# A change to a kernel

A Trainium2 kernel in Tile for eight cores. Each change is traced through the code before it is run; then its result is given, and at the end why.

## The inputs

From the reference program:

~~~python
D_MODEL = 1024
BATCH = 1
SEQ = 2048
DEPTH = 1
D_INNER = 2 * D_MODEL
GLA_WIDTH = D_INNER // 2
MLSTM_WIDTH = D_INNER - GLA_WIDTH
GLA_HEADS = 4
GLA_KEY_WIDTH = GLA_WIDTH // 2
GLA_DK = GLA_KEY_WIDTH // GLA_HEADS
GLA_DV = GLA_WIDTH // GLA_HEADS
GLA_GATE_RANK = 16
GLA_GATE_TAU = 16.0
MLSTM_HEADS = 4
MLSTM_DH = MLSTM_WIDTH // MLSTM_HEADS
QKV_BLOCK = 4
QKV_NBLOCKS = MLSTM_WIDTH // QKV_BLOCK
CONV_WIDTH = 4
CHUNK = 64
EPS = 1e-6
SPLIT_SIZES = (GLA_KEY_WIDTH, GLA_KEY_WIDTH, GLA_WIDTH, GLA_WIDTH, GLA_GATE_RANK, MLSTM_WIDTH, MLSTM_WIDTH)
PROJ_WIDTH = sum(SPLIT_SIZES)
kernel_name = "hymba_style_gla_mlstm_hybrid"
_first_inputs = setup_float32
_narrow_inputs = setup_float32
~~~

The reference program's inputs, by name, type and shape, before any split over the cores:

~~~text
x: bfloat16 [1, 2048, 1024]
norm_g: bfloat16 [1024]
w_in: bfloat16 [1024, 5136]
w_gla_gate_up: bfloat16 [16, 512]
b_gla_gate: bfloat16 [512]
gla_norm_g: bfloat16 [4, 256]
conv_w: bfloat16 [4, 1024]
conv_b: bfloat16 [1024]
w_q_m: bfloat16 [256, 4, 4]
w_k_m: bfloat16 [256, 4, 4]
w_v_m: bfloat16 [256, 4, 4]
w_igate: bfloat16 [3072, 4]
b_igate: bfloat16 [4]
w_fgate: bfloat16 [3072, 4]
b_fgate: bfloat16 [4]
mlstm_norm_g: bfloat16 [4, 256]
mlstm_skip: bfloat16 [1024]
w_out: bfloat16 [2048, 1024]
final_norm_g: bfloat16 [1024]
~~~

## The kernel

This version passes the check below. Parts that the changes do not touch are left out, as marked.

~~~python
import contextlib
import numpy as np
import concourse.bass as bass
import concourse.tile as tile
from concourse import mybir
from concourse.libnrt import (
    PhysicalAddress,
    get_dma_mask_from_physical,
    logical_to_physical_core_id,
)
BF = mybir.dt.bfloat16
F32 = mybir.dt.float32
I32 = mybir.dt.int32
ACT = mybir.ActivationFunctionType
OP = mybir.AluOpType
POOL = mybir.EngineType.Pool
GROUPS = [list(range(8))]
T = 1024
NT = 8
EPS = 1e-6
def input_shard_spec():
    return {}
def _const_tables():
    j = np.arange(128)[:, None]
    i = np.arange(128)[None, :]
    ident = (j == i).astype(np.float32)
    tri = (j <= i).astype(np.float32)
    pbias = np.where(j <= i, 0.0, 1e30).astype(np.float32)
    blk = (j // 4 == i // 4).astype(np.float32)
    ones = np.ones((128, 128), np.float32)
    cmask = np.full((128, 16), -1e30, np.float32)
# ... lines 32 to 34 left out
    sel7 = np.zeros((128, 128), np.float32)
    sel7[7, :] = 1.0
    common = np.concatenate([ident, blk, tri, pbias, ones, cmask, sel7], axis=1)
    half = np.zeros((2, 128, 9), np.float32)
# ... lines 39 to 43 left out
def kernel(tc: tile.TileContext, ins: dict, outs: list) -> None:
# ... lines 45 to 53 left out
    v, s, g, pe, sy = nc.vector, nc.scalar, nc.gpsimd, nc.tensor, nc.sync
    st = contextlib.ExitStack()
    with st:
        P = st.enter_context(tc.sbuf_pool(name="persist", bufs=1))
        W = st.enter_context(tc.sbuf_pool(name="work", bufs=2))
        J = st.enter_context(tc.sbuf_pool(name="junkp", bufs=1))
        F4 = st.enter_context(tc.sbuf_pool(name="f4", bufs=4))
        T2 = st.enter_context(tc.sbuf_pool(name="t2", bufs=6))
        X4 = st.enter_context(tc.sbuf_pool(name="x4", bufs=4))
# ... lines 63 to 67 left out
        def fill(dt=F32):
            return PB.tile([128, 512 if dt == F32 else 1024], dt, tag="fill", name="fill")
        grecv = P.tile([128, 8, 16], F32, name="grecv")
        recvS = P.tile([128, 770], BF, name="recvS")
        orecv = [P.tile([128, 2, 8, 64], BF, name=f"orecv{r}") for r in range(4)]
        xp = [X4.tile([128, 2, 1024], BF, tag="x4", name=f"x{i}") for i in range(4)]
        uT = P.tile([128, 8, T], BF, name="uT")
        wbuf = P.tile([128, 8192], BF, name="wbuf")
        yrecv = [wbuf[:].rearrange("p (r d) -> p r d", r=8), uT[:]]
        cc = st.enter_context(
            tc.collective(
                replica_groups=GROUPS,
                shared_outs=[grecv[:], recvS[:]] + [o[:] for o in orecv] + [wbuf[:], uT[:]],
# ... lines 81 to 84 left out
        sy.dma_start(out=xp[0][:, 0:1, :], in_=xv[:, 0:1, :])
        sy.dma_start(out=xp[0][:, 1:2, :], in_=xv[:, 1:2, :])
        sy.dma_start(out=xp[1][:], in_=xv[:, 2:4, :])
# ... lines 88 to 91 left out
        halo = T2.tile([3, 1024], BF, tag="t2", name="halo")
# ... lines 93 to 95 left out
        def wload(wt, off, n):
            sy.dma_start(out=wt, in_=w_in[:, bass.ds(off, n)].rearrange("(k p) n -> p k n", p=128))
        wxm = P.tile([128, 8, 256], BF, name="wxm")
        wload(wxm[:], 3088 + h * 256, 256)
        sy.dma_start(out=xp[2][:], in_=xv[:, 4:6, :])
        sy.dma_start(out=xp[3][:], in_=xv[:, 6:8, :])
        ctab = P.tile([128, common_np.shape[1] - 256], F32, name="ctab_s")
        sy.dma_start(out=ctab[:], in_=common_d[:, 256:])
# ... lines 104 to 122 left out
        for off, n, src in [
# ... lines 124 to 127 left out
        ]:
            g.dma_start(out=vecb[:, off : off + n], in_=src)
# ... lines 130 to 136 left out
        wzg = wbuf[:, 3200:5248].rearrange("p (k n) -> p k n", k=8)
        wzm = wbuf[:, 5248:7296].rearrange("p (k n) -> p k n", k=8)
        v.memset(wbuf[:, 7296:8192], 0.0)
        wq = T2.tile([128, 8, 128], BF, tag="t2", name="wq")
# ... lines 141 to 143 left out
        wload(wzg, 2048 + h * 256, 256)
        wload(wzm, 4112 + h * 256, 256)
        wload(wq[:], h * 128, 128)
        wouts = P.tile([128, 16, 1024], BF, name="wouts")
        fg = P.tile([128, 1024], BF, name="fg")
        sy.dma_start(out=fg[:], in_=ins["final_norm_g"][:].partition_broadcast(128))
        def load_wouts():
            for q in range(4):
                sy.dma_start(out=wouts[:, q * 4 : q * 4 + 4, :],
                             in_=w_out[q * 512 : (q + 1) * 512, :].rearrange("(k p) n -> p k n", p=128))
        trif = ctab[:, 0:128]
        pbias = ctab[:, 128:256]
        onesf = ctab[:, 256:384]
        cmask = ctab[0:16, 384:400]
        sel7 = ctab[0:16, 400:528]
        idf = ident[:, 0:128]
        blkf = ident[:, 128:256]
        flag = htab[:, 0:1]
        idb = P.tile([128, 128], BF, name="idb")
        v.tensor_copy(out=idb[:], in_=idf)
        trii = trif.bitcast(I32)
        epsb = P.tile([128, 1], F32, name="epsb")
        v.memset(epsb[:], EPS)
        oneb = P.tile([128, 1], F32, name="oneb")
        v.memset(oneb[:], 1.0)
        zero1 = P.tile([128, 1], F32, name="zero1")
        v.memset(zero1[:], 0.0)
# ... lines 171 to 177 stand in the diff
        nbg = P.tile([128, 1], F32, name="nbg")
        g.tensor_scalar(out=nbg[:], in0=vecb[:, 24:25], scalar1=-1.0, scalar2=None, op0=OP.mult)
        ssq = P.tile([128, 9], F32, name="ssq")
        rstd = P.tile([128, 9], F32, name="rstd")
        hT = P.tile([128, 8, 3], BF, name="hT")
# ... lines 183 to 196 stand in the diff
                for k2 in range(4):
                    for t in range(2):
                        pe.transpose(tw[kk][:, k2 * 256 + t * 128 : k2 * 256 + (t + 1) * 128],
                                     xp[p][:, t, (kk * 4 + k2) * 128 : (kk * 4 + k2 + 1) * 128], idb[:])
            return tw
        def tr_ev(p, tw):
            for k2 in range(4):
                for kk in range(2):
                    k = kk * 4 + k2
                    dst = uT[:, k, p * 256 : (p + 1) * 256]
                    src = tw[kk][:, k2 * 256 : (k2 + 1) * 256]
                    if kk == 0:
                        s.activation(dst, src, ACT.Copy, scale=vec[:, k : k + 1])
                    else:
                        v.tensor_scalar(out=dst, in0=src, scalar1=vec[:, k : k + 1], scalar2=None, op0=OP.mult)
        rB = P.tile([128, T], F32, name="rB")
        xmT = P.tile([128, 2, 3 + T], BF, name="xmT")
        cT = P.tile([128, 2, T], BF, name="cT")
        def stats(p):
            for t in (2 * p, 2 * p + 1):
# ... lines 217 to 223 stand in the diff
                pe.matmul(bk[:, t * 128 : (t + 1) * 128],
                          rstd[:, n * 4 + t : n * 4 + t + 1].to_broadcast([128, 128]), idf, start=True, stop=True)
            s.copy(rB[:, n * 512 : (n + 1) * 512], bk[:])
        def xm_mm(n, t):
            bk = bank()
            for k in range(8):
                pe.matmul(bk[:], wxm[:, k, t * 128 : (t + 1) * 128], uT[:, k, n * 512 : (n + 1) * 512],
                          start=(k == 0), stop=(k == 7))
            return bk
# ... lines 233 to 243 stand in the diff
        t1 = transposes(1)
        tr_ev(0, t0)
        stats(0)
        tr_ev(1, t1)
        b00 = xm_mm(0, 0)
        t2 = transposes(2)
        t3 = transposes(3)
        tr_ev(2, t2)
        stats(1)
        tr_ev(3, t3)
        hb = bank(BF)
        for k in range(8):
            pe.transpose(hb[:, k * 4 : k * 4 + 3], hn[:, k * 128 : (k + 1) * 128], idb[0:3, 0:3])
        v.tensor_tensor(out=hT[:], in0=hb[:, 0:32].rearrange("p (k c) -> p k c", c=4)[:, :, 0:3],
                        in1=vec[:, 0:8].unsqueeze(2).to_broadcast([128, 8, 3]), op=OP.mult)
        b01 = xm_mm(0, 1)
# ... lines 260 to 271 left out
        vg = P.tile([128, NT, 256], BF, name="vg")
        rtok = P.tile([128, NT, 16], BF, name="rtok")
        def vr_mm(t):
            tw = fill()
# ... lines 276 to 278 left out
        def vr_ev(t, tw):
            rs_ = rstd[:, t : t + 1]
            if t % 2 == 0:
                s.activation(rtok[:, t, :], tw[:, 256:272], ACT.Copy, scale=rs_)
                s.activation(vg[:, t, :], tw[:, 0:256], ACT.Copy, scale=rs_)
            else:
                v.tensor_scalar(out=rtok[:, t, :], in0=tw[:, 256:272], scalar1=rs_, scalar2=None, op0=OP.mult)
                v.tensor_scalar(out=vg[:, t, :], in0=tw[:, 0:256], scalar1=rs_, scalar2=None, op0=OP.mult)
# ... lines 287 to 290 left out
        v.tensor_copy(out=vec[:, 8:18], in_=vecb[:, 8:18])
        dg = P.tile([128, 2, 4, 128], BF, name="dg")
        for t in range(2):
            for k in range(4):
                v.tensor_scalar(out=dg[:, t, k, :], in0=idb[:], scalar1=vec[:, 8 + t * 4 + k : 9 + t * 4 + k],
                                scalar2=None, op0=OP.mult)
# ... lines 297 to 299 left out
        for q in range(6):
            v.tensor_tensor(
                out=bd[:, q, :].rearrange("p (n e) -> p n e", e=4),
                in0=blkf.rearrange("p (n e) -> p n e", e=4),
                in1=bd4[:, q, :].unsqueeze(1).to_broadcast([128, 32, 4]), op=OP.mult)
        def conv(n, t):
            bk = bank()
            for k in range(4):
                pe.matmul(bk[:], dg[:, t, k, :], xmT[:, t, n * 512 + k : n * 512 + k + 512],
                          start=(k == 0), stop=(k == 3))
            s.activation(cT[:, t, n * 512 : (n + 1) * 512], bk[:], ACT.Silu, bias=vec[:, 16 + t : 17 + t])
        conv(0, 0)
        conv(0, 1)
        bdt_ps = fill(BF)
        for q in range(6):
            pe.transpose(bdt_ps[:, q * 128 : (q + 1) * 128], bd[:, q, :], idb[:])
        bdt = T2.tile([128, 1024], BF, tag="t2", name="bdt")
# ... lines 317 to 321 left out
        wg_ps = fill()
# ... lines 323 to 331 left out
        v.tensor_scalar(out=kq[:].rearrange("p t c -> p (t c)"), in0=wg_ps[:, 128:384], scalar1=1.0 / 16,
                        scalar2=None, op0=OP.mult)
        tw0 = vr_mm(0)
        vr_ev(0, tw0)
        tw1 = vr_mm(1)
        vr_ev(1, tw1)
        gps = bank()
        for c in range(NT):
            gsl = gps[:, c * 8 : c * 8 + 8]
            for t in range(2):
                pe.matmul(gsl, cT[:, t, c * 128 : (c + 1) * 128], wgc[:, t * 8 : t * 8 + 8], start=(t == 0), stop=False)
            for t in range(2):
                pe.matmul(gsl, xmT[:, t, 3 + c * 128 : 3 + (c + 1) * 128], wgc[:, 16 + t * 8 : 24 + t * 8],
                          start=False, stop=(t == 1))
        gpart = P.tile([128, 4, 2, 8, 2], F32, name="gpart")
        for a in range(2):
            v.tensor_copy(out=gpart[:, :, a, :, :],
                          in_=gps[:, 0:64].rearrange("p (c q e) -> p e c q", c=8, q=2))
        inc = cc.remote_dma_broadcast_einops(
# ... lines 351 to 356 stand in the diff
        v.tensor_reduce(out=gsum[:].rearrange("p a c q -> p (a c q)"),
                        in_=grecv[:].rearrange("p (e a) j -> p (a j) e", a=2),
                        axis=mybir.AxisListType.X, op=OP.add)
        ia = P.tile([128, 16], F32, name="ia")
        lm = P.tile([128, 16], F32, name="lm")
        gsv = gsum[:].rearrange("p a c q -> p (a c) q")
        v.tensor_scalar(out=lm[:], in0=gsv[:, :, 1], scalar1=bg[:, 1:2], scalar2=None, op0=OP.add)
        v.tensor_scalar(out=ia[:], in0=gsv[:, :, 0], scalar1=bg[:, 0:1], scalar2=None, op0=OP.add)
        s.activation(lm[:], lm[:], ACT.Softplus, scale=-1.0)
        v.memset(wouts[:, 0:16:4, 0:1], 0.0)
# ... lines 367 to 374 stand in the diff
                tt = t2 * 2 + t
                for c in range(2):
                    pe.matmul(bk[:, t * 256 + c * 128 : t * 256 + (c + 1) * 128],
                              xmT[:, c, 3 + tt * 128 : 3 + (tt + 1) * 128], bd[:, 4 + c, :], start=True, stop=True)
            s.copy(vm[:, t2 * 2 : t2 * 2 + 2, 0:256], bk[:].rearrange("p (t e) -> p t e", t=2))
        rps = bank(BF)
        for t in range(NT):
            pe.transpose(rps[0:16, t * 128 : (t + 1) * 128], rtok[:, t, :], idb[:])
        bps = bank()
        pe.matmul(bps[:, 0:16], trif, lm[:], start=True, stop=True)
        pe.matmul(bps[:, 16:32], onesf, lm[:], start=True, stop=True)
        rT = T2.tile([16, T], BF, tag="t2", name="rT")
        v.tensor_copy(out=rT[:], in_=rps[0:16, :])
        vm_step(0)
        vm_step(1)
        tot = P.tile([128, 16], F32, name="tot")
        v.tensor_copy(out=tot[:], in_=bps[:, 16:32])
        inc_ = P.tile([128, 16], F32, name="inc_")
        v.tensor_tensor_scan(out=inc_[:], data0=tot[:], data1=zero1[:].to_broadcast([128, 16]), initial=0.0,
                             op0=OP.add, op1=OP.add)
        Bt = P.tile([128, 16], F32, name="Bt")
        v.tensor_tensor(out=inc_[:], in0=inc_[:], in1=tot[:], op=OP.subtract)
        v.tensor_tensor(out=Bt[:], in0=bps[:, 0:16], in1=inc_[:], op=OP.add)
        gt = P.tile([128, 16], F32, name="gt")
        v.tensor_tensor(out=gt[:], in0=ia[:], in1=Bt[:], op=OP.add)
        L = F4.tile([128, T], F32, tag="f4", name="L")
        Sp = F4.tile([128, T], F32, tag="f4", name="Sp")
        for n in range(2):
            sl = slice(n * 512, (n + 1) * 512)
            zp = bank()
            pe.matmul(zp[:], wup[:], rT[:, sl], start=True, stop=True)
            s.activation(L[:, sl], zp[:], ACT.Softplus, scale=-1.0, bias=nbg[:])
        gtp = bank()
        pe.transpose(gtp[0:16, 0:128], gt[:], idf)
        kraw = T2.tile([128, T], BF, tag="t2", name="kraw")
# ... lines 410 to 418 stand in the diff
            v.tensor_tensor(out=dst[:, sl], in0=bk[:], in1=rB[:, sl], op=OP.mult)
        def F(m):
# ... lines 421 to 427 stand in the diff
                state["k"] += 1
                m -= 1
                if state["k"] == 8:
                    state["pend"].append((state["bk"], dst, n))
                    state["k"] = 0
                    state["i"] += 1
        F(8)
        cm = P.tile([16, 128], F32, name="cm")
        gT = P.tile([16, 128], F32, name="gT")
        v.tensor_copy(out=gT[:], in_=gtp[0:16, 0:128])
        v.tensor_tensor_scan(out=cm[:], data0=gT[:], data1=gT[:], initial=-1e30, op0=OP.max, op1=OP.max)
        dgm = P.tile([16, 16], F32, name="dgm")
        v.tensor_scalar(out=dgm[:], in0=idf[0:16, 0:16], scalar1=cm[:, 127:128], scalar2=None, op0=OP.mult)
        cps = bank()
        pe.matmul(cps[0:16, 0:16], onesf[0:16, 0:16], dgm[:], start=True, stop=True)
        F(4)
        def scan(n):
            sl = slice(n * 512, (n + 1) * 512)
            v.tensor_tensor_scan(out=Sp[:, sl], data0=L[:, sl], data1=zero1[:].to_broadcast([128, 512]),
                                 initial=0.0 if n == 0 else Sp[:, 511:512], op0=OP.add, op1=OP.add)
        off = P.tile([16, 16], F32, name="off")
        v.tensor_tensor(out=off[:], in0=cps[0:16, 0:16], in1=cmask, op=OP.add)
# ... lines 450 to 461 left out
        ev_one()
        scan(1)
        nM = F4.tile([128, 8, 128], F32, tag="f4", name="nM")
        for n in range(2):
            s.copy(nM[:, n * 4 : n * 4 + 4, :].rearrange("p c t -> p (c t)"), mb[n][:])
        F(8)
        mt = P.tile([128, 16], F32, name="mt")
        v.tensor_tensor(out=mt[:], in0=mtp[:, 0:16], in1=Bt[:], op=OP.subtract)
        Mp = P.tile([128, 9], F32, name="Mp")
        v.tensor_scalar(out=Mp[:, 0:1], in0=mtp[:, 16:17], scalar1=flag, scalar2=None, op0=OP.mult)
# ... lines 472 to 474 left out
        v.tensor_copy(out=rf[:, 8:9], in_=Sp[:, T - 1 : T])
        eg2 = P.tile([128, 16], F32, name="eg2")
        v.tensor_tensor(out=eg2[:, 0:8], in0=rf[:, 0:8], in1=rf[:, 1:9], op=OP.subtract)
        v.tensor_scalar(out=eg2[:, 8:16], in0=rf[:, 0:8], scalar1=-1.0, scalar2=None, op0=OP.mult)
        df = F4.tile([128, T], F32, tag="f4", name="df")
        v.tensor_tensor(out=df[:].rearrange("p (c t) -> p c t", t=128), in0=Sp3,
                        in1=rf[:, 0:8].unsqueeze(2).to_broadcast([128, 8, 128]), op=OP.subtract)
        ke = T2.tile([128, T], BF, tag="t2", name="ke")
        s.activation(ke[:], df[:], ACT.Exp, scale=1.0 / 16)
        s.activation(eg2[:], eg2[:], ACT.Exp, scale=1.0 / 16)
        eg = eg2[:, 0:8]
        injg = eg2[:, 8:16]
        v.tensor_copy(out=Mp[:, 1:9], in_=nM[:, :, 127])
        def own(name, src):
            d = P.tile([128, 8], F32, name=name + "d")
            o = P.tile([128, 8], F32, name=name)
            v.tensor_tensor(out=d[:], in0=src[:, 8:16], in1=src[:, 0:8], op=OP.subtract)
            v.scalar_tensor_tensor(out=o[:], in0=d[:], scalar=flag, in1=src[:, 0:8], op0=OP.mult, op1=OP.add)
            return o
        gow = own("gow", gt)
        mow = own("mow", mt)
# ... lines 496 to 511 stand in the diff
        ktk = T2.tile([128, T], BF, tag="t2", name="ktk")
        vm_step(2)
        vm_step(3)
        F(4)
        kps = bank(BF)
        for c in range(8):
            pe.transpose(kps[:, c * 128 : (c + 1) * 128], kg[:, c * 128 : (c + 1) * 128], idb[:])
        s.copy(ktk[:], kps[:])
        Q = P.tile([128, 2, 256], F32, name="Q")
        Rb = P.tile([128, 8, 256], BF, name="Rb")
        sendS = P.tile([128, 770], BF, name="sendS")
        C = P.tile([128, 2, 2, 257], F32, name="C")
        Cb = P.tile([128, 8, 2, 257], BF, name="Cb")
        def km_step(c):
            bk = bank()
            for d in range(2):
                pe.matmul(bk[:, d * 128 : (d + 1) * 128], cT[:, d, c * 128 : (c + 1) * 128], kq[:, d, :],
                          start=True, stop=True)
            km = W.tile([128, 256], BF, tag="km", name="km")
            s.activation(km[:], bk[:, 0:256], ACT.Copy, scale=wkx[:, c : c + 1])
            return km
        def gla_state(c):
            bk = bank()
            pe.matmul(bk[:, 0:256], ktk[:, c * 128 : (c + 1) * 128], vg[:, c, :], start=True, stop=True)
            if c == 0:
                v.tensor_copy(out=Q[:, 0, :], in_=bk[:, 0:256])
            else:
                v.scalar_tensor_tensor(out=Q[:, c % 2, :], in0=Q[:, (c - 1) % 2, :], scalar=eg[:, c - 1 : c],
                                       in1=bk[:, 0:256], op0=OP.mult, op1=OP.add)
            s.activation(Rb[:, c + 1, :] if c < 7 else sendS[:, 0:256], Q[:, c % 2, :], ACT.Copy,
                         scale=eg[:, c : c + 1])
        def ml_state(c, km):
            for d in range(2):
                bk = bank()
                pe.matmul(bk[:, 0:257], km[:, d * 128 : (d + 1) * 128], vm[:, c, :], start=True, stop=True)
                nx = (c + 1) % 2
                if c == 0:
                    v.tensor_copy(out=C[:, nx, d, :], in_=bk[:, 0:257])
                else:
                    dst = C[:, nx, d, :] if c < 7 else sendS[:, 256 + d * 257 : 256 + (d + 1) * 257]
                    v.scalar_tensor_tensor(out=dst, in0=C[:, c % 2, d, :], scalar=dec[:, c : c + 1],
                                           in1=bk[:, 0:257], op0=OP.mult, op1=OP.add)
                if c < 7:
                    if d == 0:
                        g.tensor_copy(out=Cb[:, c + 1, d, :], in_=C[:, nx, d, :])
                    else:
                        s.copy(Cb[:, c + 1, d, :], C[:, nx, d, :])
        kmT = X4.tile([128, 2, T], BF, tag="x4", name="kmT")
        def kmT_step(j):
            d, n = j // 2, j % 2
# ... lines 562 to 573 stand in the diff
                kmT_step(c)
            if len(state["pend"]) > 1 or c % 2 == 1:
# ... lines 576 to 581 stand in the diff
            pa = PhysicalAddress.from_phys(ph)
# ... lines 583 to 629 stand in the diff
                sy.dma_start(out=xres[a * 64 : (a + 1) * 64, r, :],
                             in_=x[bass.ds(pid * 64 + (a * 1024 + r * 512), 64), :])
        ini = P.tile([128, 770], BF, name="ini")
        ps1.close()
        PT = st.enter_context(tc.psum_pool(name="pt", bufs=2))
        PZ = st.enter_context(tc.psum_pool(name="pz", bufs=1))
# ... lines 636 to 642 stand in the diff
            return PZ.tile([128, 2, 128], F32, tag="sp", name="sp")
        def gla_a(pr):
            c0 = pr * 2
            sp = spair()
            for i in range(2):
                pe.matmul(sp[:, i, :], kg[:, cs(c0 + i)], qg[:, cs(c0 + i)], start=True, stop=True)
            v.copy_predicated(out=stg[:, c0 : c0 + 2, :], mask=trii.unsqueeze(1).to_broadcast([128, 2, 128]),
                              data=sp[:])
            return None
# ... lines 652 to 674 stand in the diff
            for e in range(2):
                for i in range(2):
                    pe.transpose(tp[:, (e * 2 + i) * 128 : (e * 2 + i + 1) * 128], on[:, i, e * 128 : (e + 1) * 128], idb[:])
            return tp
        def gla_c(pr, tp):
            c0 = pr * 2
            r, o2 = pr // 2, (pr % 2) * 256
            for e in range(2):
                v.scalar_tensor_tensor(out=oT[r][:, e, o2 : o2 + 256], in0=tp[:, e * 256 : (e + 1) * 256],
                                       scalar=vec[:, 22 + e : 23 + e], in1=szT[:, e, c0 * 128 : c0 * 128 + 256],
                                       op0=OP.mult, op1=OP.mult)
            if pr % 2 == 1:
                exchange(r)
        def ml_a(pr):
            c0 = pr * 2
            sp = spair()
            for i in range(2):
                for d in range(2):
                    pe.matmul(sp[:, i, :], kmT[:, d, cs(c0 + i)], cT[:, d, cs(c0 + i)], start=(d == 0), stop=(d == 1))
            sm = W.tile([128, 2, 128], BF, tag="sm", name="sm")
            v.tensor_tensor(out=sm[:], in0=sp[:], in1=Eb[:, c0 : c0 + 2, :], op=OP.mult)
# ... lines 696 to 703 stand in the diff
                omm = PO.tile([128, 512], F32, tag="o", name="om")
                pe.matmul(omm[:, 0:257], sm[:, i, :], vm[:, c, :], start=True, stop=False)
                for d in range(2):
                    if c:
                        pe.matmul(omm[:, 0:257], qw[:, d, cs(c)], Cb[:, c, d, :], start=False, stop=False)
# ... lines 709 to 725 stand in the diff
            tmp = W.tile([128, 2, 256], BF, tag="tmp", name="tmp")
            tsl = slice(c0 * 128, c0 * 128 + 256)
            for e in range(2):
                v.scalar_tensor_tensor(out=tmp[:, e, :], in0=tp[:, e * 256 : (e + 1) * 256],
                                       scalar=vec[:, 20 + e : 21 + e], in1=sc[:, e, tsl], op0=OP.mult, op1=OP.add)
            v.tensor_tensor(out=oT[2 + r][:, :, o2 : o2 + 256], in0=tmp[:], in1=szT[:, 2:4, tsl], op=OP.mult)
            if pr % 2 == 1:
                exchange(2 + r)
        def exchange(q):
            rs = cc.sems[2 + q]
# ... lines 736 to 771 stand in the diff
        def gather(r):
            yo = yout[r]
            rs = cc.sems[6 + r]
            for arm in tc.SwitchCoreId([POOL], n=512):
                rk = arm.logical % 8
                b0 = arm.logical - rk
                phs = [logical_to_physical_core_id((b0 + i) % 128, arm.node_id_4, trn_type="TRN2") for i in range(8)]
                masks = [get_dma_mask_from_physical(phs[i], phs[0]) for i in range(8)]
                if rk == 0:
                    cc.wait_inc(rs, sum(bin(m).count("1") for m in masks[1:]), acquire=[yrecv[r]])
                else:
                    pa = PhysicalAddress.from_phys(phs[0])
                    cc.remote_dma(yrecv[r][:, rk, :], yo[:], remote_sem=rs, pid=pa.pnc,
                                  routing_id=arm.pa.rid, dma_engine_mask=masks[rk])
        def own_rows(r):
            for a in range(2):
                row = a * 1024 + r * 512
                sy.dma_start(out=out[row : row + 64, :], in_=yout[r][a * 64 : (a + 1) * 64, :])
        def store(r):
            for a in range(2):
                row = a * 1024 + r * 512
# ... lines 793 to 800 stand in the diff
            sms[u] = gla_a(p) if k == "g" else ml_a(p)
# ... lines 802 to 835 stand in the diff
~~~

## The check

Each version is built for the chip and then run in the instruction-level simulator with its race detector on. The run must end, and the outputs must be finite and agree with the reference within bounds. A version can fail by a data race, a semaphore race, a deadlock, NaN or inf, wrong values, a read of memory that it has not written, or a refusal by the build. The simulator fills memory that was never written with NaN and refuses most reads of bytes that still belong to an earlier tile. Tile gives a tile its slot at its first write; tiles of one tag take their slots in the order in which the code first writes them, while other ready work may be reordered; a deadlock over slots is found when the kernel is built.

## Change 1, to the kernel above

~~~diff
--- before.py
+++ after.py
@@ -171,7 +171,7 @@
         lnq = P.tile([128, 1], F32, name="lnq")
         v.memset(lnq[:], -0.5 * float(np.log(128.0)))
         warm = P.tile([128, 1], F32, name="warm")
-        s.activation(warm[:], oneb[:], ACT.Sqrt)
+        s.activation(warm[:], oneb[:], ACT.Silu)
         vec = P.tile([128, 25], F32, name="vec")
         v.tensor_copy(out=vec[:, 0:8], in_=vecb[:, 0:8])
         g.tensor_copy(out=vec[:, 18:25], in_=vecb[:, 18:25])
@@ -183,14 +183,12 @@
         def rms_stats(dst, src, n, t):
             junk = J.tile([128, 1024], BF, tag=f"junk{t % 2}", name="junk")
             if t % 2 == 0:
-                s.activation(junk[0:n, :], src, ACT.Square, accum_out=dst)
+                s.activation(junk[0:n, :], src, ACT.Square, scale=1.0 / 32, accum_out=dst)
             else:
-                v.scalar_tensor_tensor(out=junk[0:n, :], in0=src, scalar=1.0, in1=src,
+                v.scalar_tensor_tensor(out=junk[0:n, :], in0=src, scalar=1.0 / 1024, in1=src,
                                        op0=OP.mult, op1=OP.mult, accum_out=dst)
-        def rstd_of(dst, src, inv_n, n=128):
-            i = s.activation(dst, src, ACT.Sqrt, bias=epsb[0:n, :], scale=inv_n)
-            v.reciprocal(out=dst, in_=dst)
-            return i
+        def rstd_of(dst, src):
+            g.tensor_scalar(out=dst, in0=src, scalar1=EPS, scalar2=-0.5, op0=OP.add, op1=OP.pow)
         def transposes(p):
             tw = [fill(BF), fill(BF)]
             for kk in range(2):
@@ -217,7 +215,7 @@
                 rms_stats(ssq[:, t : t + 1], xp[p][:, t % 2, :], 128, t)
         def rstds(n):
             sl = slice(n * 4, n * 4 + 4)
-            rstd_of(rstd[:, sl], ssq[:, sl], 1.0 / 1024)
+            rstd_of(rstd[:, sl], ssq[:, sl])
         def rows(n):
             bk = bank()
             for t in range(4):
@@ -233,11 +231,11 @@
         def xm_ev(n, t, bk):
             v.tensor_tensor(out=xmT[:, t, 3 + n * 512 : 3 + (n + 1) * 512], in0=bk[:],
                             in1=rB[:, n * 512 : (n + 1) * 512], op=OP.mult)
-        man = tc.manual_schedule(engines={mybir.EngineType.PE, mybir.EngineType.Activation, mybir.EngineType.DVE})
+        man = tc.manual_schedule(engines={mybir.EngineType.PE, mybir.EngineType.Activation, mybir.EngineType.DVE, POOL})
         man.__enter__()
         hn = T2.tile([3, 1024], BF, tag="t2", name="hn")
         rms_stats(ssq[0:3, 8:9], halo[:], 3, 0)
-        rstd_of(rstd[0:3, 8:9], ssq[0:3, 8:9], 1.0 / 1024, 3)
+        rstd_of(rstd[0:3, 8:9], ssq[0:3, 8:9])
         v.tensor_scalar(out=hn[:], in0=halo[:], scalar1=rstd[0:3, 8:9], scalar2=flag[0:3, :],
                         op0=OP.mult, op1=OP.mult)
         t0 = transposes(0)
@@ -351,6 +349,13 @@
             grecv[:], gpart[:].rearrange("p e a c q -> p (e a c q)"), remote_sem=cc.sems[0],
             rearrange="R p (S q) -> S p R q", sizes={"q": 16})
         cc.wait_inc(cc.sems[0], inc, acquire=[grecv[:]])
+        vm = P.tile([128, NT, 257], BF, name="vm")
+        g.memset(vm[:, :, 256:257], 1.0)
+        stg = J.tile([128, 8, 128], BF, tag="junk0", name="stg")
+        g.memset(stg[:], 0.0)
+        sc = X4.tile([128, 2, T], BF, tag="x4", name="sc")
+        for c in range(2):
+            g.tensor_scalar(out=sc[:, c, :], in0=cT[:, c, :], scalar1=vec[:, 18 + c : 19 + c], scalar2=None, op0=OP.mult)
         for t in range(2, 6):
             vr_ev(t, vr_mm(t))
         gsum = P.tile([128, 2, 8, 2], F32, name="gsum")
@@ -367,8 +372,6 @@
         load_wouts()
         for t in range(6, 8):
             vr_ev(t, vr_mm(t))
-        vm = P.tile([128, NT, 257], BF, name="vm")
-        g.memset(vm[:, :, 256:257], 1.0)
         def vm_step(t2):
             bk = fill()
             for t in (0, 1):
@@ -410,9 +413,9 @@
         qraw = T2.tile([128, T], BF, tag="t2", name="qraw")
         szT = P.tile([128, 4, T], BF, name="szT")
         items = [(wk, 0, kraw[:], n) for n in range(2)] + [(wq[:], 0, qraw[:], n) for n in range(2)]
-        for c in range(4):
-            items += [(wzg if c < 2 else wzm, (c % 2) * 128, szT[:, c, :], n) for n in range(2)]
-        state = {"i": 0, "k": 0, "bk": None, "pend": []}
+        for n in range(2):
+            items += [(wzg if c < 2 else wzm, (c % 2) * 128, szT[:, c, :], n) for c in range(4)]
+        state = {"i": 0, "k": 0, "bk": None, "pend": [], "fill": fill}
         def ev_one():
             bk, dst, n = state["pend"].pop(0)
             sl = slice(n * 512, (n + 1) * 512)
@@ -421,7 +424,7 @@
             while m > 0 and state["i"] < len(items):
                 wt, col, dst, n = items[state["i"]]
                 if state["k"] == 0:
-                    state["bk"] = fill()
+                    state["bk"] = state["fill"]()
                 k = state["k"]
                 pe.matmul(state["bk"][:], wt[:, k, col : col + 128], uT[:, k, n * 512 : (n + 1) * 512],
                           start=(k == 0), stop=(k == 7))
@@ -496,16 +499,14 @@
         mex = P.tile([128, 3, 8], F32, name="mex")
         v.tensor_tensor(out=mex[:, 0, :], in0=gow[:], in1=Mp[:, 1:9], op=OP.subtract)
         v.tensor_tensor(out=mex[:, 1, :], in0=Mp[:, 0:8], in1=Mp[:, 1:9], op=OP.subtract)
-        v.tensor_scalar(out=mex[:, 2, :], in0=mow[:], scalar1=-1.0, scalar2=None, op0=OP.mult)
+        v.tensor_scalar(out=mex[:, 2, :], in0=mow[:], scalar1=-2.0,
+                        scalar2=float(np.log(EPS)), op0=OP.mult, op1=OP.add)
         s.activation(mex[:], mex[:], ACT.Exp)
         wkx = mex[:, 0, :]
         dec = mex[:, 1, :]
         enm = mex[:, 2, :]
         wi = F4.tile([128, 8, 128], F32, tag="f4", name="wi")
         g.tensor_tensor(out=wi[:], in0=nM[:], in1=Mp[:, 0:8].unsqueeze(2).to_broadcast([128, 8, 128]), op=OP.subtract)
-        sc = X4.tile([128, 2, T], BF, tag="x4", name="sc")
-        for c in range(2):
-            g.tensor_scalar(out=sc[:, c, :], in0=cT[:, c, :], scalar1=vec[:, 18 + c : 19 + c], scalar2=None, op0=OP.mult)
         ev_one()
         kg = P.tile([128, T], BF, name="kg")
         v.tensor_tensor(out=kg[:], in0=kraw[:], in1=ke[:], op=OP.mult)
@@ -562,12 +563,43 @@
             tw = bank()
             pe.matmul(tw[:], kq[:, d, :], cT[:, d, n * 512 : (n + 1) * 512], start=True, stop=True)
             s.copy(kmT[:, d, n * 512 : (n + 1) * 512], tw[:])
+        qe = T2.tile([128, T], BF, tag="t2", name="qe")
+        wib = T2.tile([128, T], BF, tag="t2", name="wib")
+        wib2 = T2.tile([128, T], BF, tag="t2", name="wib2")
+        qgi = T2.tile([128, T], BF, tag="t2", name="qgi")
+        E = F4.tile([128, 8, 128], F32, tag="f4", name="E")
+        Eb = J.tile([128, 8, 128], BF, tag="junk1", name="Eb")
+        qg = P.tile([128, T], BF, name="qg")
+        qw = X4.tile([128, 2, T], BF, tag="x4", name="qw")
+        qwi = X4.tile([128, 2, T], BF, tag="x4", name="qwi")
+        def loop_extra(c):
+            if c == 0:
+                s.activation(wib[:], wi[:].rearrange("p c t -> p (c t)"), ACT.Exp, scale=-1.0)
+            elif c == 2:
+                s.activation(wib2[:], nM[:].rearrange("p c t -> p (c t)"), ACT.Exp, scale=-1.0, bias=Mp[:, 0:1])
+            elif c == 4:
+                s.activation(qe[:], df[:], ACT.Exp, scale=-1.0 / 16, bias=lnq[:])
+            elif c == 6:
+                s.activation(Eb[:], E[:], ACT.Exp, scale=-1.0)
+            if c in (1, 2):
+                g.tensor_tensor(out=qw[:, c - 1, :], in0=cT[:, c - 1, :], in1=wib[:], op=OP.mult)
+            if c in (4, 5):
+                g.tensor_tensor(out=qwi[:, c - 4, :], in0=cT[:, c - 4, :], in1=wib2[:], op=OP.mult)
+            for e in {0: (0, 1), 1: (2,), 2: (3,), 3: (4,), 4: (5, 6), 5: (7,)}.get(c, ()):
+                v.scalar_tensor_tensor(out=E[:, e, :], in0=nM[:, e, :], scalar=gow[:, e : e + 1], in1=pbias,
+                                       op0=OP.subtract, op1=OP.max)
+            if c == 5:
+                v.tensor_tensor(out=qg[:], in0=qraw[:], in1=qe[:], op=OP.mult)
+            if c >= 6:
+                for q in range(4 * (c - 6), 4 * (c - 6) + 4):
+                    v.tensor_scalar(out=qgi[:, q * 128 : (q + 1) * 128], in0=qg[:, q * 128 : (q + 1) * 128],
+                                    scalar1=injg[:, q : q + 1], scalar2=None, op0=OP.mult)
         kms = km_step(0)
         F(4)
         for c in range(8):
             gla_state(c)
             nkm = km_step(c + 1) if c < 7 else None
-            F(3)
+            F(3 if c < 4 else 2)
             ml_state(c, kms)
             kms = nkm
             if c < 4:
@@ -576,6 +608,7 @@
                 if state["pend"]:
                     ev_one()
             F(2)
+            loop_extra(c)
         rs = cc.sems[1]
         for arm in tc.SwitchCoreId([POOL], n=512):
             ph = logical_to_physical_core_id((arm.logical ^ 1) % 128, arm.node_id_4, trn_type="TRN2")
@@ -583,47 +616,11 @@
             cc.remote_dma(recvS[:], sendS[:], remote_sem=rs, pid=pa.pnc, routing_id=arm.pa.rid,
                           dma_engine_mask=0xFFFF)
         cc.wait_inc(rs, 16, acquire=[recvS[:]])
-        qe = T2.tile([128, T], BF, tag="t2", name="qe")
-        s.activation(qe[:], df[:], ACT.Exp, scale=-1.0 / 16, bias=lnq[:])
-        wib = T2.tile([128, T], BF, tag="t2", name="wib")
-        s.activation(wib[:], wi[:].rearrange("p c t -> p (c t)"), ACT.Exp, scale=-1.0)
-        wib2 = T2.tile([128, T], BF, tag="t2", name="wib2")
-        s.activation(wib2[:], nM[:].rearrange("p c t -> p (c t)"), ACT.Exp, scale=-1.0, bias=Mp[:, 0:1])
-        E = F4.tile([128, 8, 128], F32, tag="f4", name="E")
-        Eb = J.tile([128, 8, 128], BF, tag="junk1", name="Eb")
-        qg = P.tile([128, T], BF, name="qg")
-        qw = X4.tile([128, 2, T], BF, tag="x4", name="qw")
-        qwi = X4.tile([128, 2, T], BF, tag="x4", name="qwi")
-        qgi = T2.tile([128, T], BF, tag="t2", name="qgi")
-        stg = J.tile([128, 8, 128], BF, tag="junk0", name="stg")
-        g.memset(stg[:], 0.0)
         while state["pend"]:
             ev_one()
-        v.tensor_tensor(out=qg[:], in0=qraw[:], in1=qe[:], op=OP.mult)
-        F(8)
-        for c in range(8):
-            v.tensor_scalar(out=qgi[:, c * 128 : (c + 1) * 128], in0=qg[:, c * 128 : (c + 1) * 128],
-                            scalar1=injg[:, c : c + 1], scalar2=None, op0=OP.mult)
-        for c in range(8):
-            v.scalar_tensor_tensor(out=E[:, c, :], in0=nM[:, c, :], scalar=gow[:, c : c + 1], in1=pbias,
-                                   op0=OP.subtract, op1=OP.max)
-            if c == 3:
-                F(8)
-                ev_one()
-        s.activation(Eb[:], E[:], ACT.Exp, scale=-1.0)
-        nsilu = 0
-        while state["i"] < len(items) or state["pend"]:
-            F(8)
-            ev_one()
-            done = (len(items) - 8, state["i"] - len(state["pend"]))
-            while nsilu < 4 and done[1] >= 4 + (nsilu + 1) * 2:
-                s.activation(szT[:, nsilu, :], szT[:, nsilu, :], ACT.Silu)
-                nsilu += 1
-        def qws():
-            for c in range(2):
-                v.tensor_tensor(out=qw[:, c, :], in0=cT[:, c, :], in1=wib[:], op=OP.mult)
-            for c in range(2):
-                v.tensor_tensor(out=qwi[:, c, :], in0=cT[:, c, :], in1=wib2[:], op=OP.mult)
+        def silu_z(c, n):
+            sl = slice(n * 512, (n + 1) * 512)
+            s.activation(szT[:, c : c + 2, sl], szT[:, c : c + 2, sl], ACT.Silu)
         xres = P.tile([128, 2, 1024], BF, name="xres")
         for r in range(2):
             for a in range(2):
@@ -636,7 +633,10 @@
         PO = st.enter_context(tc.psum_pool(name="po", bufs=4))
         PC = st.enter_context(tc.psum_pool(name="pc", bufs=1))
         oT = [T2.tile([128, 2, 512], BF, tag="t2", name=f"oT{r}") for r in range(4)]
+        def fill2():
+            return PC.tile([128, 512], F32, tag="acc", name="accf")
         yout = [None, None]
+        state["fill"] = fill2
         def cs(c):
             return slice(c * 128, (c + 1) * 128)
         def spair():
@@ -652,23 +652,25 @@
         def gla_b(pr, sm):
             c0 = pr * 2
             og = PO.tile([128, 512], F32, tag="o", name="og")
-            ss = W.tile([128, 2], F32, tag="ssg", name="ssg")
             for i in range(2):
                 o_ = og[:, i * 256 : (i + 1) * 256]
                 pe.matmul(o_, stg[:, c0 + i, :], vg[:, c0 + i, :], start=True, stop=False)
                 if c0 + i:
                     pe.matmul(o_, qg[:, cs(c0 + i)], Rb[:, c0 + i, :], start=False, stop=False)
                 pe.matmul(o_, qgi[:, cs(c0 + i)], ini[:, 0:256], start=False, stop=True)
-            views = [og[:, 0:256], og[:, 256:512]]
+            return [og[:, 0:256], og[:, 256:512]]
+        def gla_q(pr, views):
+            ss = W.tile([128, 2], F32, tag="ssg", name="ssg")
             for i in range(2):
                 j1 = W.tile([128, 256], BF, tag="j1", name="j1")
-                s.activation(j1[:], views[i], ACT.Square, accum_out=ss[:, i : i + 1])
-            s.activation(ss[:], ss[:], ACT.Sqrt, bias=epsb[:], scale=1.0 / 256)
-            return views, ss
+                s.activation(j1[:], views[i], ACT.Square, scale=1.0 / 16, accum_out=ss[:, i : i + 1])
+            return ss, None
+        def gla_r(pr, ss, dn):
+            rstd_of(ss[:], ss[:])
         def on_step(views, ss):
             on = W.tile([128, 2, 256], BF, tag="on", name="on")
             for i in range(2):
-                s.activation(on[:, i, :], views[i], ACT.Copy, scale=ss[:, i : i + 1])
+                s.activation(on[:, i, :], views[i][:, 0:256], ACT.Copy, scale=ss[:, i : i + 1])
             return on
         def tr_step(on):
             tp = PT.tile([128, 512], BF, tag="tp", name="tp")
@@ -696,8 +698,6 @@
             return sm
         def ml_b(pr, sm):
             c0 = pr * 2
-            ss = W.tile([128, 2], F32, tag="ssm", name="ssm")
-            dn = W.tile([128, 2], F32, tag="dn", name="dn")
             views = []
             for i in range(2):
                 c = c0 + i
@@ -709,17 +709,22 @@
                 for d in range(2):
                     pe.matmul(omm[:, 0:257], qwi[:, d, cs(c)], ini[:, 256 + d * 257 : 256 + (d + 1) * 257],
                               start=False, stop=(d == 1))
-                s.copy(dn[:, i : i + 1], omm[:, 256:257])
+                views.append(omm)
+            return views
+        def ml_q(pr, views):
+            ss = W.tile([128, 2], F32, tag="ssm", name="ssm")
+            dn = W.tile([128, 2], F32, tag="dn", name="dn")
+            for i in range(2):
+                s.activation(dn[:, i : i + 1], views[i][:, 256:257], ACT.Square, scale=float(EPS ** 0.5))
                 j1 = W.tile([128, 256], BF, tag="j1", name="j1")
-                s.activation(j1[:], omm[:, 0:256], ACT.Square, accum_out=ss[:, i : i + 1])
-                views.append(omm[:, 0:256])
-            d2 = W.tile([128, 2], F32, tag="d2", name="d2")
-            v.scalar_tensor_tensor(out=d2[:], in0=dn[:], scalar=-1.0, in1=enm[:, c0 : c0 + 2], op0=OP.mult, op1=OP.max)
-            v.tensor_tensor(out=dn[:], in0=dn[:], in1=d2[:], op=OP.max)
-            v.scalar_tensor_tensor(out=dn[:], in0=dn[:], scalar=EPS, in1=dn[:], op0=OP.mult, op1=OP.mult)
+                s.activation(j1[:], views[i][:, 0:256], ACT.Square, scale=1.0 / 16, accum_out=ss[:, i : i + 1])
+            return ss, dn
+        def ml_r(pr, ss, dn):
+            c0 = pr * 2
             for i in range(2):
-                s.activation(ss[:, i : i + 1], ss[:, i : i + 1], ACT.Sqrt, scale=1.0 / 256, bias=dn[:, i : i + 1])
-            return views, ss
+                v.scalar_tensor_tensor(out=ss[:, i : i + 1], in0=dn[:, i : i + 1], scalar=enm[:, c0 + i : c0 + i + 1],
+                                       in1=ss[:, i : i + 1], op0=OP.max, op1=OP.add)
+            g.tensor_scalar(out=ss[:], in0=ss[:], scalar1=-0.5, scalar2=None, op0=OP.pow)
         def ml_c(pr, tp):
             c0 = pr * 2
             r, o2 = pr // 2, (pr % 2) * 256
@@ -736,36 +741,42 @@
             inc = cc.remote_dma_broadcast_einops(
                 orecv[q][:], oT[q][:], remote_sem=rs, rearrange="R p c (S t) -> S p c R t", sizes={"t": 64})
             cc.wait_inc(rs, inc, acquire=[orecv[q][:]])
-        def outmm(q, n):
-            acc = PC.tile([128, 512], F32, tag="acc", name="acc")
-            if True:
-                for hh in range(4):
-                    for c in range(2):
-                        row = (q // 2) * 8 + hh * 2 + c
-                        pe.matmul(acc[:], orecv[q][:, c, 2 * hh : 2 * hh + 2, :].rearrange("p a t -> p (a t)"),
-                                  wouts[:, row, n * 512 : (n + 1) * 512],
-                                  start=(hh == 0 and c == 0), stop=(hh == 3 and c == 1))
+        def outmm(q, n, late):
+            if late:
+                acc = PO.tile([128, 512], F32, tag="o", name="acco")
+            else:
+                acc = PC.tile([128, 512], F32, tag="acc", name="acc")
+            for hh in range(4):
+                for c in range(2):
+                    row = (q // 2) * 8 + hh * 2 + c
+                    pe.matmul(acc[:], orecv[q][:, c, 2 * hh : 2 * hh + 2, :].rearrange("p a t -> p (a t)"),
+                              wouts[:, row, n * 512 : (n + 1) * 512],
+                              start=(hh == 0 and c == 0), stop=(hh == 3 and c == 1))
             return acc
-        yacc = [None, None]
-        def outproj_gla(r):
-            yacc[r] = F4.tile([128, 1024], F32, tag="f4", name=f"yacc{r}")
-            for n in range(2):
-                acc = outmm(r, n)
-                v.tensor_tensor(out=yacc[r][:, n * 512 : (n + 1) * 512], in0=acc[:],
-                                in1=xres[:, r, n * 512 : (n + 1) * 512], op=OP.add)
-        def outproj_mlstm(r):
-            y = F4.tile([128, 1024], F32, tag="f4", name="y")
+        yacc, yy, ysv = [None, None], [None, None], [None, None]
+        def outg(r, n, late=False):
+            if n == 0:
+                yacc[r] = F4.tile([128, 1024], F32, tag="f4", name=f"yacc{r}")
+            acc = outmm(r, n, late)
+            v.tensor_tensor(out=yacc[r][:, n * 512 : (n + 1) * 512], in0=acc[:],
+                            in1=xres[:, r, n * 512 : (n + 1) * 512], op=OP.add)
+        def outm(r, n, late=False):
+            if n == 0:
+                yy[r] = F4.tile([128, 1024], F32, tag="f4", name=f"y{r}")
+                ysv[r] = P.tile([128, 4], F32, name=f"ys{r}")
+            y, ys = yy[r], ysv[r]
+            sl = slice(n * 512, (n + 1) * 512)
+            acc = outmm(2 + r, n, late)
+            v.tensor_tensor(out=y[:, sl], in0=acc[:], in1=yacc[r][:, sl], op=OP.add)
+            jj = W.tile([128, 512], BF, tag="jj", name="jj")
+            s.activation(jj[:], y[:, sl], ACT.Square, scale=1.0 / 32, accum_out=ys[:, n : n + 1])
+            eng = g if n == 0 else v
+            eng.tensor_tensor(out=yacc[r][:, sl], in0=y[:, sl], in1=fg[:, sl], op=OP.mult)
+        def outn(r):
+            ys = ysv[r]
             yo = T2.tile([128, 1024], BF, tag="t2", name=f"yout{r}")
-            ys = W.tile([128, 4], F32, tag="ys", name="ys")
-            for n in range(2):
-                sl = slice(n * 512, (n + 1) * 512)
-                acc = outmm(2 + r, n)
-                v.tensor_tensor(out=y[:, sl], in0=acc[:], in1=yacc[r][:, sl], op=OP.add)
-                jj = W.tile([128, 512], BF, tag="jj", name="jj")
-                s.activation(jj[:], y[:, sl], ACT.Square, accum_out=ys[:, n : n + 1])
-                g.tensor_tensor(out=yacc[r][:, sl], in0=y[:, sl], in1=fg[:, sl], op=OP.mult)
-            v.tensor_tensor(out=ys[:, 2:3], in0=ys[:, 0:1], in1=ys[:, 1:2], op=OP.add)
-            rstd_of(ys[:, 3:4], ys[:, 2:3], 1.0 / 1024)
+            v.scalar_tensor_tensor(out=ys[:, 2:3], in0=ys[:, 0:1], scalar=EPS, in1=ys[:, 1:2], op0=OP.add, op1=OP.add)
+            g.tensor_scalar(out=ys[:, 3:4], in0=ys[:, 2:3], scalar1=-0.5, scalar2=None, op0=OP.pow)
             s.activation(yo[:, 0:512], yacc[r][:, 0:512], ACT.Copy, scale=ys[:, 3:4])
             v.tensor_scalar(out=yo[:, 512:1024], in0=yacc[r][:, 512:1024], scalar1=ys[:, 3:4], scalar2=None, op0=OP.mult)
             yout[r] = yo
@@ -793,8 +804,8 @@
                 sy.dma_start(
                     out=out[row + 64 : row + 512, :].rearrange("(c t) d -> t c d", t=64),
                     in_=yrecv[r][a * 64 : (a + 1) * 64, 1:8, :])
-        units = [("g", p) for p in range(4)] + [("m", p) for p in range(4)]
-        sms, vs, tps = {}, {}, {}
+        units = [("g", 0), ("g", 1), ("m", 0), ("m", 1), ("g", 2), ("g", 3), ("m", 2), ("m", 3)]
+        sms, vs, qs = {}, {}, {}
         NU = 8
         def A(u):
             k, p = units[u]
@@ -802,34 +813,56 @@
         def B(u):
             k, p = units[u]
             vs[u] = (gla_b if k == "g" else ml_b)(p, sms[u])
+            qs[u] = (gla_q if k == "g" else ml_q)(p, vs[u])
+        def Rr(u):
+            k, p = units[u]
+            (gla_r if k == "g" else ml_r)(p, *qs[u])
         A(0)
+        A(1)
         v.tensor_scalar(out=ini[:], in0=recvS[:], scalar1=flag, scalar2=None, op0=OP.mult)
-        for u in range(NU + 1):
+        silu_z(0, 0)
+        B(0)
+        Rr(0)
+        for u in range(NU):
+            on = on_step(vs[u], qs[u][0])
             if u + 1 < NU:
-                A(u + 1)
-            if u > 0:
-                views, ss = vs[u - 1]
-                v.reciprocal(out=ss[:], in_=ss[:])
-                on = on_step(views, ss)
-            if u < NU:
-                B(u)
-            if u > 0:
-                tp = tr_step(on)
-                k, p = units[u - 1]
-                (gla_c if k == "g" else ml_c)(p, tp)
-            if u == 1:
-                qws()
+                B(u + 1)
+            if u + 2 < NU:
+                A(u + 2)
+            if u + 1 < NU:
+                Rr(u + 1)
+            tp = tr_step(on)
+            k, p = units[u]
+            (gla_c if k == "g" else ml_c)(p, tp)
+            if u < 4:
+                F(8)
+                ev_one()
+            if u == 0:
+                silu_z(2, 0)
+            if u == 2:
+                silu_z(0, 1)
             if u == 4:
-                outproj_gla(0)
+                silu_z(2, 1)
+            if u == 4:
+                outg(0, 0)
+            if u == 5:
+                outg(0, 1)
             if u == 6:
-                outproj_gla(1)
-        outproj_mlstm(0)
+                outm(0, 0)
+        outm(0, 1)
+        outn(0)
+        outg(1, 0, True)
+        outg(1, 1, True)
+        outm(1, 0, True)
+        outm(1, 1, True)
+        outn(1)
         gather(0)
-        outproj_mlstm(1)
         gather(1)
         with tc.manual_schedule(engines={mybir.EngineType.SP}):
             own_rows(0)
+            sync = P.tile([1, 2], BF, name="sync")
+            sy.dma_start(out=sync[:], in_=orecv[3][0:1, 0, 0, 0:2])
+            store(0)
             own_rows(1)
-            store(0)
             store(1)
         man.__exit__(None, None, None)
~~~

### Trace

1. Hunks in order.
 - `warm` uses Silu. `rms_stats` folds 1/1024 into its scale. `rstd_of` becomes a Pool `tensor_scalar` with add and pow.
 - `rstds` and the halo call match. Pool joins `manual_schedule`.
 - `vm`, `stg` (junk0) and `sc` (x4) are written right after the gate wait.
 - `items` runs n outermost for szT, and `state["fill"]` is added.
 - `mex` row 2 becomes -2·mow + ln EPS.
 - `loop_extra` writes wib, wib2, qe, qgi (t2), E (f4), Eb (junk1), qw, qwi (x4) and qg inside the state loop. The post-loop block goes.
 - `fill2` uses the PC bank. B splits into B and Rr. The output projection splits into `outg`, `outm` and `outn`. Units are reordered. `sync` is added and `store(0)` moves on SP.

2. Arithmetic. ACT Square with scale 1/32 gives x²/1024, and the DVE form multiplies by 1/1024 once. Pool then gives (ms+EPS)^-0.5, which equals sqrt followed by reciprocal. For heads, 1/16 squared is 1/256. For mLSTM, `dn` is (0.001·n)², that is EPS·n², and `enm` is EPS·exp(-2m). Their max plus mean square is the old EPS·max(|n|, exp(-m))² + ss/256, and the pow follows. In `outn`, (ys0+EPS)+ys1 matches. The operands are fp32 in SBUF, so Pool touches no PSUM.

3. Is a half-filled bank left in `ps1` when it closes? There are 12 items of 8 matmuls, 96 steps. Visible calls before the loop: 8+4+8+4+4 = 28 (450 to 461 are left out). Loop: c=0..3 give 3+2 each (20), c=4..7 give 2+2 each (16). The total is 64, so `k` is 0 and 8 items are done. Four `F(8)` calls at u=0..3 finish 96 exactly, and each `ev_one` has one pending entry. An extra unseen F would upset this, but the exact sum argues against one.

4. Evictions in the loop. After c=0: 33 steps, items 3 and 4 pending. c=1: 36, pop item 3. c=2: 41, pop item 4, so qraw is complete before qg at c=5. c=3 pops item 5, c=5 item 6, c=7 item 7. The drain takes item 8. At most two banks are pending with one filling, at c=1, where F(3)/F(2) are unchanged.

5. Does Silu ever see z that is not evicted? Items 5 to 8 are szT c=0..3 at n=0, all in before `silu_z(0, 0)`. Items 9 to 12 are n=1, evicted at u=0..3. `silu_z(0, 1)` at u=2 needs items 9 and 10; `silu_z(2, 1)` at u=4 needs 11 and 12. Readers: g0 and g1 (u=0,1) use columns 0 to 511 of rows 0 and 1; m0 at u=2 uses rows 2 and 3, activated at u=0; g2 is u=4; m2 is u=6. Each reader comes after its Silu.

6. `loop_extra` writers. E chunks are 0,1 / 2 / 3 / 4 / 5,6 / 7, all eight by c=5, before Eb at c=6. wib at c=0 feeds qw at c=1,2 (indices 0,1). wib2 at c=2 feeds qwi at c=4,5 (indices 0,1). qe at c=4 feeds qg at c=5. qgi chunks 0..3 at c=6 and 4..7 at c=7. Nothing later lacks a writer.

7. Can a slot wait on a later instruction? x4: xp0..3, then sc, kmT, qw, qwi, each taking a slot of an x tile done with long before. f4: L, Sp, nM, df; wi takes L's slot after `scan(1)`, E takes Sp's after df and rf. Then wi, df, nM and E are finished before yacc0, y0, yacc1, y1. t2: kraw and ke end at kg; ktk, wib, qraw, wib2, qe and qgi are written in turn, while wq ends with item 4, wib at c=2, and qraw and qe at c=5. At most six are live. Later come oT0, oT2, oT1, oT3 beside qgi, then yout0 in the sixth slot; yout1 takes a sent one. junk0 holds stg after the statistics tiles as far as printed.

8. PSUM. PT 2 + PZ 1 + PO 4 + PC 1 is 8 banks. At u, `on_step` reads the views of u before B(u+1) takes at most two PO banks. PC holds a fill evicted in the same trip at u=0..3, and from u=4 an acc evicted by its add. The late accs go to PO after all units. A(0) and A(1) share the one PZ bank, and A(1)'s write waits only for A(0)'s copy. `sm` is consumed by B(u+1) before A(u+2) needs another.

9. Does Pool in program order deadlock the cores? Every core sends gpart, then waits; sends sendS, then waits; exchanges in the order 0, 2, 1, 3 on separate `cc.sems[2 + q]`; then gathers. Each send precedes the wait of its own stage in the same order on all cores, so no cycle closes. The pow for `Rr(u+1)` is queued before `gla_c`/`ml_c` of u, and so before that trip's exchange; its inputs come from B(u+1), which needs only earlier exchanges.

10. May a peer's gather land in rank 0's wbuf or uT while projection matmuls still read them? `gather(0)` now follows both `outn` calls, which need orecv[3] from rank 0. Rank 0's oT[3] depends on szT rows 2,3 at n=1, so on item 12's matmuls. The Trainium skill says matmuls complete in program order, so items 9 to 11 and all uT reads are also done.

11. Tail. `sync` copies four bytes of orecv[3], filled under the exchange's acquire, to a private tile. `store(0)` reads wbuf; on rank 0 the gather's `cc.wait_inc` with acquire of yrecv[0] comes before it. Other ranks read their own weights and the memset tail, as nothing remote writes there. ys0 and ys1 have distinct names, so they do not share a persistent slot; growth is small and the total cannot be formed.

12. Weighing. No printed line produces a certain fault. The riskiest new access is the gather into wbuf/uT with projections running as late as u=3; `outn(1)`'s dependence on exchange 3 closes it. The fill handover into `fill2` rests on 64 being a multiple of 8. The forecast is a pass, with residual doubt over unseen F calls and hidden slot users.

Verdict before the run: it passes the check (chance of passing: 80 in 100).

### Result

The version was refused by the build.

~~~text
AssertionError: tensor_scalar on nc.gpsimd: op0=add and op1=pow must each be one of bypass, add, subtract, mult, max, min, is_equal, is_gt, is_ge, is_le, is_lt, the Pool engine's TENSOR_SCALAR op set (neuron-cc: NCC_IXCG966 "Instruction engine check failed (Pool)"; a bit-vector op pair is a Vector-engine-only form there, NCC_IBIR766). not_equal and the bit-vector ops run on nc.vector.tensor_scalar; divide, pow, mod and abs_max on neither engine's tensor_scalar
~~~

## Trying a fix

The message refuses a `tensor_scalar` on `nc.gpsimd` with op0=add and op1=pow. In its printed lists, pow is outside the Pool set and runs on neither engine's `tensor_scalar`. The pair stands in the new body of `rstd_of`, first reached by the halo call after `hn`. The same slip follows as op0=pow in `ml_r` and in `outn`, so moving these lines to `nc.vector` would not help. A repair has to supply x^-0.5 from supported operations at all three places. Sqrt on ScalarE followed by `v.reciprocal` did so before the change. The sums are already scaled to means: `rstd_of` still needs bias EPS, with `epsb` cut to 3 partitions for the halo, while `ml_r` and `outn` already include it. Everything else in the change can stay.

~~~diff
--- before.py
+++ after.py
@@ -188,6 +188,7 @@
                 v.scalar_tensor_tensor(out=junk[0:n, :], in0=src, scalar=1.0 / 1024, in1=src,
                                        op0=OP.mult, op1=OP.mult, accum_out=dst)
-        def rstd_of(dst, src):
-            g.tensor_scalar(out=dst, in0=src, scalar1=EPS, scalar2=-0.5, op0=OP.add, op1=OP.pow)
+        def rstd_of(dst, src, n=128):
+            s.activation(dst, src, ACT.Sqrt, bias=epsb[0:n, :])
+            v.reciprocal(out=dst, in_=dst)
         def transposes(p):
             tw = [fill(BF), fill(BF)]
@@ -236,5 +237,5 @@
         hn = T2.tile([3, 1024], BF, tag="t2", name="hn")
         rms_stats(ssq[0:3, 8:9], halo[:], 3, 0)
-        rstd_of(rstd[0:3, 8:9], ssq[0:3, 8:9])
+        rstd_of(rstd[0:3, 8:9], ssq[0:3, 8:9], 3)
         v.tensor_scalar(out=hn[:], in0=halo[:], scalar1=rstd[0:3, 8:9], scalar2=flag[0:3, :],
                         op0=OP.mult, op1=OP.mult)
@@ -725,5 +726,6 @@
                 v.scalar_tensor_tensor(out=ss[:, i : i + 1], in0=dn[:, i : i + 1], scalar=enm[:, c0 + i : c0 + i + 1],
                                        in1=ss[:, i : i + 1], op0=OP.max, op1=OP.add)
-            g.tensor_scalar(out=ss[:], in0=ss[:], scalar1=-0.5, scalar2=None, op0=OP.pow)
+            s.activation(ss[:], ss[:], ACT.Sqrt)
+            v.reciprocal(out=ss[:], in_=ss[:])
         def ml_c(pr, tp):
             c0 = pr * 2
@@ -777,5 +779,6 @@
             yo = T2.tile([128, 1024], BF, tag="t2", name=f"yout{r}")
             v.scalar_tensor_tensor(out=ys[:, 2:3], in0=ys[:, 0:1], scalar=EPS, in1=ys[:, 1:2], op0=OP.add, op1=OP.add)
-            g.tensor_scalar(out=ys[:, 3:4], in0=ys[:, 2:3], scalar1=-0.5, scalar2=None, op0=OP.pow)
+            s.activation(ys[:, 3:4], ys[:, 2:3], ACT.Sqrt)
+            v.reciprocal(out=ys[:, 3:4], in_=ys[:, 2:3] if False else ys[:, 3:4])
             s.activation(yo[:, 0:512], yacc[r][:, 0:512], ACT.Copy, scale=ys[:, 3:4])
             v.tensor_scalar(out=yo[:, 512:1024], in0=yacc[r][:, 512:1024], scalar1=ys[:, 3:4], scalar2=None, op0=OP.mult)
~~~

No pow remains in the printed lines, and each mean receives EPS once. No tile is added. `outn` loses its Pool instruction, but the Pool multiply in `outm(1, 0)` still waits for exchange 3 and precedes `gather(0)`, so peers cannot write rank 0's buffers early. The build stopped at the first pow, so later slot, space or scheduling faults of the large reorder may still be hidden. The traced counts favour a pass. Chance of passing: 77 in 100.

The patched version passed the check.

The run confirms that the patch cures the fault for the check: the build accepts the kernel and the outputs hold (the patched version was not run on a chip). It gives up the part of the change that took the root off ScalarE. In `ml_r`, EPS is a factor inside `dn` and `enm`, so "each mean receives EPS once" holds only elsewhere. `ys[:, 2:3] if False else ys[:, 3:4]` always means `ys[:, 3:4]` and should be shortened to it.

## Why change 1 failed

The deciding rule comes from the message: an engine's `tensor_scalar` takes its ops from a fixed set, and each of `op0` and `op1` is held to it. Shapes, data and ordering play no part.

Before the change the root was `ACT.Sqrt` on ScalarE, followed by `v.reciprocal` or, for the heads, by the reciprocal in the unit loop. The printed Pool `tensor_scalar` calls, such as `nbg` and `sc`, used only `OP.mult`.

On a chip. The build refuses this version, so no program exists and nothing reaches a chip.

The trace in hindsight. Step 2 went wrong. It checked the algebra and closed legality with "The operands are fp32 in SBUF, so Pool touches no PSUM". Memory and dtype were checked, but whether Pool's `tensor_scalar` accepts `OP.pow` was assumed. Step 12 then named the gather as the riskiest access and did not weigh the new op.

Step 9 is also false in its reasoning. "Every core sends gpart, then waits" treats `cc.wait_inc` as holding Pool. Without `block_collective=True` it executes nothing here, and later accesses to the acquired buffers wait. Its finding of no cycle does not depend on that hold.

Step 10 says that both `outn` calls need orecv[3]. `outn(0)` needs only orecv[0] and orecv[2]. Orecv[3] is read in `outm(1, 0)` and `outm(1, 1)`. In the patched version `outn` has no Pool instruction, so the order before `gather(0)` rests on the Pool multiply in `outm(1, 0)`, which reads a `y` made from orecv[3]. The step's conclusion holds.

The recount in steps 3 and 4 stands for the printed calls: 28 + 20 + 16 = 64, and 32 more make 96. Lines 450 to 461 are left out, so the total rests on there being no `F` call in them. The run of the patched version showed no second fault.

To carry over. When a change moves arithmetic to Pool's `tensor_scalar`, check `op0` and `op1` one by one against the ops that this instruction form takes on that engine, separately from memory, dtype and algebra.
